# A change to a kernel

A Trainium2 kernel in raw Bass. Each change is traced through the code before it is run; then its result is given, and at the end why.

## The inputs

From the reference program:

~~~python
D_MODEL = 1024
BATCH = 1
SEQ = 256
DEPTH = 1
DEC_BATCH = 8
DEC_SEQ = 1
PAST_LEN = 1024
PAGE_SIZE = 128
GDN_HEADS = 8
GDN_DK = 128
GDN_DV = 128
CONV_WIDTH = 4
GDN_CHUNK = 64
GDN_QK_W = GDN_HEADS * GDN_DK
GDN_V_W = GDN_HEADS * GDN_DV
CONV_DIM = 2 * GDN_QK_W + GDN_V_W
MLA_HEADS = 8
Q_LORA = 512
KV_LORA = 512
QK_NOPE = 128
QK_ROPE = 64
V_HEAD = 128
MLA_V_W = MLA_HEADS * V_HEAD
ROPE_THETA = 10000.0
Q_BLOCK = 128
ATTN_SCALE = (QK_NOPE + QK_ROPE) ** -0.5
N_EXPERTS = 32
TOP_K = 4
D_EXPERT = 1024
SWIGLU_LIMIT = 7.0
SWIGLU_ALPHA = 1.702
EXPERT_BLOCK = 128
NORM_EPS = 1e-6
IN_SIZES = (CONV_DIM, GDN_V_W, GDN_HEADS, GDN_HEADS, Q_LORA, KV_LORA, QK_ROPE, D_MODEL, D_MODEL)
IN_COLS = CONV_DIM + GDN_V_W + 2 * GDN_HEADS + Q_LORA + KV_LORA + QK_ROPE + 2 * D_MODEL
kernel_name = 'hybrid_gdn_mla_moe_adaln_step'
~~~

The reference program's inputs, by name, type and shape:

~~~text
x_prompt: float32 [1, 256, 1024]
x_sample: float32 [8, 1, 1024]
c_prompt: float32 [1, 1024]
c_sample: float32 [8, 1024]
cache_kv: float32 [1, 80, 128, 512]
cache_pe: float32 [1, 80, 128, 64]
state_ssm: float32 [1, 8, 8, 128, 128]
state_conv: float32 [1, 8, 3, 3072]
page_table: int32 [8, 8]
norm_mix_w: float32 [1, 1024]
norm_ffn_w: float32 [1, 1024]
w_ada: float32 [1, 1024, 6144]
b_ada: float32 [1, 6144]
w_in: float32 [1, 1024, 7248]
conv_w: float32 [1, 3072, 4]
A_log: float32 [1, 8]
dt_bias: float32 [1, 8]
gdn_norm_w: float32 [1, 128]
w_o_gdn: float32 [1, 1024, 1024]
q_norm_w: float32 [1, 512]
kv_norm_w: float32 [1, 512]
w_uq: float32 [1, 512, 1536]
w_uk: float32 [1, 8, 512, 128]
w_uv: float32 [1, 8, 512, 128]
w_o_mla: float32 [1, 1024, 1024]
w_out: float32 [1, 1024, 1024]
w_router: float32 [1, 1024, 32]
b_router: float32 [1, 32]
w_gu: float32 [1, 32, 1024, 2048]
b_gu: float32 [1, 32, 2048]
w_dn: float32 [1, 32, 1024, 1024]
b_dn: float32 [1, 32, 1024]
w_ada_final: float32 [1024, 2048]
b_ada_final: float32 [2048]
norm_final_w: float32 [1024]
~~~

## The kernel

This version passes the check below. Parts that the changes do not touch are left out, as marked.

~~~python
from contextlib import ExitStack
import numpy as np
import concourse.bass as bass
from concourse import mybir
F32 = mybir.dt.float32
I32 = mybir.dt.int32
ALU = mybir.AluOpType
ACT = mybir.ActivationFunctionType
AX = mybir.AxisListType.X
AXY = mybir.AxisListType.XY
P = 128
D = 1024
KD = D // P
NPR = 256
NSA = 8
T = NPR + NSA
H = 8
CONVT = 3 * H
RING = 6
# ... lines 20 to 23 left out
ROPE = 64
# ... lines 25 to 31 left out
NX = NJ1 - NE
FAR = 1024.0
LEVELS = 7
QK_V = (slice(0, 2 * H), slice(2 * H, 3 * H))
MOD_PRE = 10
CUM = 320
LAT_BANKS = (6, 7, 2, 3, 6, 7, 4, 5)
L2_BANKS = (4, 5, 6, 7)
VALUE_BANKS = (2, 3, 0, 1)
# ... lines 41 to 48 stand in the diff
C_U = C_FIRST
C_STR, C_PERM = C_U + P, C_U + 2 * P
C_LEV = C_PERM + P
C_COS = C_LEV + LEVELS * P
C_SIN = C_COS + T
C_NEG = C_SIN + T
C_IOTA = C_NEG + 384
C_J = C_IOTA + SLOT
C_J64 = C_J + NJ1
# ... lines 58 to 63 left out
S_NMIX, S_NFFN, S_NFIN = 0, 8, 16
S_NQ, S_NKV, S_NGDN = 24, 28, 32
S_BADA = 33
S_ALOG = S_BADA + 64
# ... lines 68 to 70 left out
S_WSM = S_CW + CONVT * 4
WSM = 16 + ROPE + 32
S_CT = S_WSM + KD * WSM
NSMALL = S_CT + KD * 32
ADA, QKV, ADA2, SSM, ZZ, CQ, CKV, UQN, UQR, UV, UK, UKT = 0, 4, 10, 22, 24, 26, 27, 28, 29, 30, 31, 32
KV_AT = (UKT + 1, UKT + 7, UKT + 13, UKT + 19)
OG, GA, GB = KV_AT[0] + 4, KV_AT[1] + 4, KV_AT[2] + 4
UV2 = KV_AT[3] + 4
OM, WO = UV2 + 1, UV2 + 3
# ... lines 80 to 86 stand in the diff
def build_program(nc, t):
    ctx = ExitStack()
    with ctx:
        def sb(name, shape, dt=F32):
            return ctx.enter_context(nc.sbuf_tensor(name, shape, dt))
        def sem(name):
            return ctx.enter_context(nc.semaphore(name))
        ring = [sb(f"ring{i}", [P, CH]) for i in range(RING)]
        con = sb("con_sb", [P, NCONST])
        small = sb("small_sb", [P, NSMALL])
        xT = sb("xT_sb", [P, KD, T])
        hT = sb("hT", [P, KD, T])
        mod = sb("mod", [P, 64, 9])
        regA = sb("regA", [P, CONVT * T])
        regB = sb("regB", [P, H, T])
        samp = regB[:, 0:3, :].rearrange("p a b -> p (a b)")[:, 0:CONVT * 32].rearrange("p (m j b) -> p m j b", m=CONVT, j=4)
# ... lines 103 to 105 left out
        bank = [banks[:, i, :] for i in range(8)]
# ... lines 107 to 110 left out
        before = con[:, C_STR:C_STR + P]
# ... lines 112 to 115 left out
        cT = small[:, S_CT:S_CT + KD * 32].rearrange("p (k c) -> p k c", k=KD)
        wsm = small[:, S_WSM:S_WSM + KD * WSM].rearrange("p (k c) -> p k c", k=KD)
        convw = small[:, S_CW:S_CW + CONVT * 4].rearrange("p (m j) -> p m j", j=4)
        qkvT = regA[:, :].rearrange("p (m t) -> p m t", t=T)
        oG = regB
        def cut(reg, at, *shape):
# ... lines 122 to 124 left out
            v = reg[:, at:at + n]
# ... lines 126 to 134 left out
        rsb = cut(regC, 2900, 2, T)
        modA = cut(regC, 2300, KD, 9)
        convp = sb("convp", [P, CONVT, 3])
        smt = cut(regC, 2500, 2, CONVT, NSA)
# ... lines 139 to 162 left out
        blocks = ((slice(0, BL), slice(0, BL)), (slice(BL, P), slice(BL, P)))
# ... lines 164 to 236 left out
        ahead_half = hT[:, :, :].rearrange("p k t -> p (k t)")[:, 0:CH // 2]
# ... lines 238 to 244 left out
        x32 = cut(regC, 0, CONVT, 32)
# ... lines 246 to 256 left out
        slot_in = [sem(f"slot_in{i}") for i in range(RING)]
        dve_line = sem("dve_line")
        act_line = sem("act_line")
        root_ready = sem("root_ready")
# ... lines 261 to 263 left out
        mod_evac = sem("mod_evac")
        mod_row = sem("mod_row")
        mod_turned = sem("mod_turned")
        h_ready = sem("h_ready")
        proj_ready = sem("proj_ready")
# ... lines 269 to 282 left out
        def stage(name):
            if name not in names:
                names[name] = sem(name)
            return names[name]
        once_steps = {
            "pe_steps": ("ab_made", "cum_ready", "oss_turned", "kpe_ready", "kpe_turned", "qlat_ready", "ltok_ready", "os_ready", "shw_ready", "os_turned", "shl_ready", "logits", "cols", "lg_ready"),
            "act_steps": ("qk_sig", "v_sig", "x32_ready", "krow_copied", "kpe_copied", "osr_copied", "os_copied", "shrow_copied"),
            "dve_steps": ("upad_zero", "qk_silu", "v_silu", "cum_read", "kpe_rot", "shw_biased", "lT_copied", "sdiag_ready", "rsc_ready", "v8_ready", "e1h_ready", "m1_ready", "items_ready"),
            "pool_steps": ("x32_zero",),
        }
        def once(name):
            for line, steps in once_steps.items():
                if name in steps:
                    return stage(line), steps.index(name) + 1
        block = ctx.enter_context(nc.Block())
        used = {}
# ... lines 299 to 305 stand in the diff
            used[ZZ + i] = (stage("z_ready"), 4 * (i + 1))
        used[CQ] = (stage("lat_ready"), 4)
        used[CKV] = (stage("lat_ready"), 8)
        used[UQN] = (stage("q_ready"), 8)
        used[UQR] = (stage("q_ready"), 12)
        used[UK] = (stage("kn_ready"), 8)
        used[UV] = (stage("vt_ready"), 4)
        used[UKT] = once("qlat_ready")
        for b in range(NSA):
            used[kv_chunk(b, 0)] = (stage("st_ready"), b // 4 + 1)
            used[kv_chunk(b, 1)] = (stage("ol_ready"), b // 4 + 1)
        used[UV2] = once("os_ready")
        for i in range(2):
            used[OG + i] = (stage("out_ready"), 4 * (i + 1))
            used[GA + i] = (stage("out_ready"), 8 + 4 * (i + 1))
            used[GB + i] = (stage("out_ready"), 16 + 4 * (i + 1))
            used[OM + i] = (stage("out_ready"), 24 + 4 * (i + 1))
            used[WO + i] = (stage("out_ready"), 32 + 4 * (i + 1))
        arrive = {}
        count = [0] * RING
        for n in range(NCH):
            count[n % RING] += 16 * (PAGES if n in KV_OF else 1)
            arrive[n] = count[n % RING]
        moe_base = list(count)
        def weights(pe, n):
            pe.wait_ge(slot_in[n % RING], arrive[n])
            return ring[n % RING][:, :].rearrange("p (k c) -> p k c", c=512)
        pe_mm = nc.tensor.matmul
# ... lines 334 to 339 left out
        def chunk_k(n, m, k):
            return ring[n % RING][:, k * 512 + m * P:k * 512 + (m + 1) * P]
# ... lines 342 to 362 left out
        SROW = slice(64, 64 + NSA)
        GROW = slice(64, 64 + NSA + 1)
        tok_tiles = ((0, slice(0, P)), (1, slice(0, P)), (2, SROW))
# ... lines 366 to 381 left out
        def moe_loads(sp):
            def load(c, e):
                if c < 4:
                    src = wgu[bass.ds(e, 1), :, CH * c:CH * (c + 1)].rearrange("a p n -> p (a n)")
                    sp.dma_start(ring[c][:, :], src).then_inc(slot_in[c], 16)
                else:
                    src = wdn[bass.ds(e, 1), c - 4, :, :].rearrange("a p n -> p (a n)")
                    sp.dma_start(ring[c][:, :], src).then_inc(slot_in[c], 16)
            for c in range(RING):
                sp.wait_ge(*used[NCH - RING + c])
# ... lines 392 to 399 left out
            def later_chunks(j, e):
                for c in range(1, RING):
# ... lines 402 to 413 left out
            sp.dma_start(ring[1][:, CH // 2:CH], wgu[1, :, CH + CH // 2:2 * CH]).then_inc(slot_in[1], 16)
            for c in range(2, RING):
# ... lines 416 to 428 left out
        def moe_tensor(pe, more_gates, more_selections, more_products):
            def gather_tile(i, r, first):
                for y in range(2):
                    mm = pe_mm(bank[2][SLOT * y:SLOT * (y + 1), :], lhsT=self_[r, i, :],
                               rhs=h2tok[r, i, 4 * y:4 * y + 4, :].rearrange("p k c -> p (k c)"),
                               start=first, stop=(i == 1), skip_group_check=True)
                return mm
            def gather_prompt():
                for i in range(2):
                    mm = gather_tile(i, slice(0, P), False)
                mm.then_inc(gathered, 1)
            def turn_gathered(first, last):
                for q in range(first, last):
                    mm = pe.transpose(bank[3][:, P * q:P * (q + 1)], gtok[:, P * q:P * (q + 1)], ident)
                return mm
            def scatter(j):
                pe.wait_ge(ytok_copied, j + 1)
                pe.wait_ge(selT_copied, j + 1)
                for q in range(4):
# ... lines 448 to 450 left out
                    for y in range(2):
                        r = slice(SLOT * y, SLOT * (y + 1))
# ... lines 453 to 461 left out
            def item(j):
                pe.wait_ge(hg_ready, j + 1)
                for c in range(4):
                    if isinstance(j, int) and j == 1 and c == 0:
                        pe.wait_ge(inputs_in, 96)
                    elif isinstance(j, int) or c > 0:
                        pe.wait_ge(slot_in[c], j * 16 + (moe_base[c] + 16))
                    else:
                        pe.wait_ge(slot_in[c], j * 16 + moe_base[c])
                    for kk in range(2):
# ... lines 472 to 475 left out
                        for x in range(4):
                            mm = pe_mm(bank[x // 2][SLOT * (x % 2):SLOT * (x % 2 + 1), :],
                                       lhsT=hg[:, k % 4, SLOT * (k // 4):SLOT * (k // 4 + 1)],
                                       rhs=weights_k[:, HALF * x:HALF * (x + 1)],
                                       start=(k == 0), stop=False, skip_group_check=True)
# ... lines 481 to 490 left out
                for x in range(4):
                    u, y = x // 2, x % 2
                    mm = pe_mm(bank[u][SLOT * y:SLOT * (y + 1), :], lhsT=pick[NE * u:NE * (u + 1), :],
                               rhs=brow[NE * u:NE * (u + 1), HALF * y:HALF * (y + 1)], start=False, stop=True, skip_group_check=True)
# ... lines 495 to 511 left out
                for m in range(8):
                    c = 4 + m // 4
                    if m % 4 == 0:
                        pe.wait_ge(slot_in[c], j * 16 + (moe_base[c] + 16))
# ... lines 516 to 519 left out
                    for y in range(2):
                        mm = pe_mm(bank[5][SLOT * y:SLOT * (y + 1), :], lhsT=actT[:, m % 4, SLOT * (m // 4):SLOT * (m // 4 + 1)],
                                   rhs=ring[c][:, D * (m % 4) + HALF * y:D * (m % 4) + HALF * (y + 1)],
                                   start=(m == 0), stop=(m == 7), skip_group_check=True)
# ... lines 524 to 530 left out
            for q in range(4):
                if q == 3:
                    pe.wait_ge(stage("x2_ready"), 2)
                for y in range(2):
                    r = slice(SLOT * y, SLOT * (y + 1))
                    mm = pe_mm(bank[LAST_BANKS[q] + y][:, 0:T], lhsT=ytok[r, P * q:P * (q + 1)], rhs=selT[r, :], start=True, stop=True)
                mm.then_inc(scattered, 1)
        def moe_scalar(act):
# ... lines 539 to 543 left out
            def item(j):
                act.wait_ge(gmin_ready, j + 1)
                A(sgm[:, :], gmn[:, :], ACT.Sigmoid, scale=1.702).then_inc(sig_ready, 1)
# ... lines 547 to 560 left out
        def moe_vector(dve, further_blocks):
# ... lines 562 to 574 left out
            choose(slice(0, 1)).then_inc(sel_new, 1)
            further_blocks()
            def item(j):
# ... lines 578 to 586 left out
                for i, r in tok_tiles:
                    ins = V.tensor_scalar(selg[r, i, :, :], iota[r, :].unsqueeze(1).to_broadcast([r.stop - r.start, 2, SLOT]),
# ... lines 589 to 603 left out
        ssm_view = [ring[(SSM + i) % RING][:, :].rearrange("p (h b v) -> p h b v", h=4, b=NSA) for i in range(2)]
        @block.sync
        def _(sp):
            sp.dma_start(small[:, 0:S_WSM], t["small"][:, 0:S_WSM]).then_inc(inputs_in, 16)
            sp.dma_start(small[:, S_CT:NSMALL], t["small"][:, S_CT:NSMALL]).then_inc(inputs_in, 16)
            sp.dma_start(xT[:, :, :], t["xT"]).then_inc(inputs_in, 16)
            sp.dma_start(con[:, 0:C_FIRST], t["con"][:, 0:C_FIRST]).then_inc(inputs_in, 16)
            phys = {}
            def read_pages(samples):
                for b in samples:
                    phys[b] = [sp.value_load(pages_sb[0:1, b * PAGES + i:b * PAGES + i + 1], min_val=0, max_val=NPHYS - 1) for i in range(PAGES)]
            def load_rotary(b):
                if b >= 4:
                    sp.wait_ge(stage("pe_used"), b - 3)
                for i in range(PAGES):
# ... lines 619 to 627 stand in the diff
                if n == KV_AT[0]:
                    sp.wait_ge(stage("rest_in"), 48)
                    read_pages(range(4))
                elif n == OG + 1:
                    read_pages((4, 5))
                elif n == KV_AT[1]:
                    load_rotary(4)
                    load_rotary(5)
                elif n == GA:
                    read_pages((6, 7))
                elif n == KV_AT[2]:
                    load_rotary(6)
                    load_rotary(7)
                if n >= RING:
                    sp.wait_ge(*used[n - RING])
                    if SSM <= n - RING < SSM + 2:
                        sp.wait_ge(stage("oss_ready"), n - RING - SSM + 1)
                dst = ring[n % RING]
                if n in KV_OF:
# ... lines 647 to 650 left out
                        sp.wait_ge(stage("ssmp_stored"), 16)
                    for i in range(PAGES):
                        sp.dma_start(dst[:, 512 * i:512 * i + 512], src[bass.ds(phys[b][i], 1), :, :].rearrange("a p c -> p (a c)")
                                     ).then_inc(slot_in[n % RING], 16)
                    if what == 0 and b < 4:
                        load_rotary(b)
                elif n == UQR:
                    sp.dma_start(dst[:, 0:2048], t["wpre"][wp_index(n), :, 0:2048]).then_inc(slot_in[n % RING], 16)
# ... lines 659 to 669 stand in the diff
        def _(pe):
            pe.wait_ge(inputs_in, 64)
            pe.wait_ge(sq_ready, 1)
            for k in range(KD):
                mm = pe_mm(bank[4][:, 0:T], lhsT=ones, rhs=hT[:, k, :], start=(k == 0), stop=(k == KD - 1))
            mm.then_inc(ss_ready, 1)
            def idle_products(b, n):
                for i in range(n):
# ... lines 678 to 681 left out
            def modulate(i, b):
                n = ada_chunk(i)
                weights(pe, n)
                for k in range(KD):
                    for q in range(4):
                        mm = pe_mm(bank[b][32 * q:32 * q + 32, 0:P], lhsT=cT[:, k, :], rhs=chunk_k(n, q, k),
                                   start=(k == 0), stop=(k == KD - 1))
                mm.then_inc(mod_ready, 1)
# ... lines 690 to 723 stand in the diff
                        mm = pe.transpose(bank[6][0:b - a, 16 * i:16 * i + 16], rsb[0:2 * H, 1, a:b], ident[0:2 * H, 0:2 * H])
                    mm.then_inc(ab_ready, 1)
                if m == 2 * H + 4:
                    pe.wait_ge(l2sq, 2 * H)
                    for i in range(2 * H):
                        mm = pe_mm(group_sum(i, slice(0, NPR)), lhsT=row_sum(i // 4, 4), rhs=sqb[:, i, :], start=(i < 4), stop=(i >= 2 * H - 4),
                                   skip_group_check=True)
                    mm.then_inc(l2ss, 1)
                if m == 2 * H + 5:
                    pe.wait_ge(l2sq, 2 * H + 1)
                    for i in range(2 * H):
# ... lines 735 to 741 stand in the diff
                for k in range(KD):
                    mm = pe_mm(bank[m % 4][:, 0:T], lhsT=chunk_k(n, m % 4, k), rhs=hT[:, k, :],
                               start=(k == 0), stop=(k == KD - 1))
                mm.then_inc(proj_ready, 1)
            def spread(i):
                if i >= 4:
                    pe.wait_ge(l2done, i - 3)
                r = slice(32 * (i % 4), 32 * (i % 4) + 4)
                pe_mm(bank[L2_BANKS[i % 4]][:, 0:T], lhsT=ident[r, 32 * (i % 4) + i // 4:32 * (i % 4) + i // 4 + 1].to_broadcast([4, P]),
                      rhs=rsb[r, 0, :], start=True, stop=True).then_inc(l2ss, 1)
# ... lines 752 to 757 left out
            pe.wait_ge(proj_evac, CONVT)
            modulate(4, 0)
            modulate(5, 1)
            turn_mod(4, 2)
            spreads(4)
            pe.wait_ge(mod_row, 5)
            modulate(6, 0)
            turn_mod(5, 3)
            spreads(8)
            pe.wait_ge(mod_row, 6)
            modulate(7, 1)
            pe.wait_ge(mod_evac, 5)
            turn_mod(6, 2)
            spreads(12)
            pe.wait_ge(mod_row, 7)
            modulate(8, 0)
            pe.wait_ge(mod_evac, 6)
            turn_mod(7, 3)
# ... lines 776 to 782 left out
            pe.wait_ge(mod_row, 8)
            modulate(9, 1)
            pe.wait_ge(mod_evac, 7)
            turn_mod(8, 2)
            for c in range(2):
                tok = slice(c * P, (c + 1) * P)
                def products(g):
# ... lines 790 to 792 left out
                    if g == 1 and c == 0:
                        pe.wait_ge(mod_evac, MOD_PRE)
                    for i in range(4):
                        h = 4 * g + i
                        mm = pe_mm(bank[b0][:, i * P:(i + 1) * P], lhsT=g_tok[:, c, h:h + 1].to_broadcast([P, P]), rhs=upto, start=True, stop=True)
                    mm.then_inc(stage("gd_prod"), 1)
                    for i in range(4):
                        h = 4 * g + i
                        pe_mm(bank[b0 + 1][:, i * P:(i + 1) * P], lhsT=beta_tok[:, c, h:h + 1].to_broadcast([P, P]), rhs=ident, start=True, stop=True)
                    if g == 0 and c == 0:
                        pe.wait_ge(mod_evac, 8)
                        turn_mod(9, 3)
# ... lines 805 to 823 left out
                def block_products(out, left, right):
                    for i in range(4):
                        for rows, cols in blocks:
                            s = slice(i * BL, (i + 1) * BL)
# ... lines 828 to 833 left out
                for i in range(MOD_GDN):
                    modulate(first + i, 4 + i)
                for g in range(2):
                    turn_mod(first + g, 7, P * g)
# ... lines 838 to 840 left out
                turn_mod(first + 2, 7, P * 2)
                for lv in range(1, LEVELS - 1):
# ... lines 843 to 847 left out
                    for g in range(2):
# ... lines 849 to 856 left out
                        if lv == 1 and g == 1:
                            pe.wait_ge(mod_evac, first + MOD_GDN)
# ... lines 859 to 875 left out
                for g in range(2):
                    pe.wait_ge(stage("x_done"), updated(c, LEVELS - 1, 0, g))
                    for i in range(4):
                        s = slice(i * P, (i + 1) * P)
                        mm = pe_mm(bank[4 + g][:, s], lhsT=XTf[:, g, s], rhs=VB[:, g, s], start=True, stop=True)
                    if c == 1:
                        for i in range(4):
                            s = slice(i * P, (i + 1) * P)
# ... lines 884 to 961 left out
            for h in range(H):
                mm = pe_mm(bank[3][32 * (h % 4):32 * (h % 4) + 2, 0:T], lhsT=row_sum(h // 4, 2), rhs=oM[:, h, :], start=(h < 4), stop=(h >= 4),
                           skip_group_check=True)
# ... lines 965 to 1007 left out
            for m in range(12):
                n = UQN if m < 8 else UQR
                pe.wait_ge(slot_in[n % RING], arrive[n])
# ... lines 1011 to 1027 left out
            pe.wait_ge(slot_in[UV % RING], arrive[UV])
            wv = ring[UV % RING][:, :].rearrange("p (c n) -> p c n", c=LORA)
            for i in VALUE_BANKS:
# ... lines 1031 to 1033 left out
                if i == 2:
                    pe.wait_ge(root_ready, 5)
# ... lines 1036 to 1040 left out
            pe.wait_ge(slot_in[UK % RING], arrive[UK])
# ... lines 1042 to 1050 left out
            pe.wait_ge(slot_in[UKT % RING], arrive[UKT])
# ... lines 1052 to 1068 left out
            def new_scores(q):
                bs = range(4 * q, 4 * q + 4)
                for b in bs:
                    half = slice(ROPE * (b % 4 // 2), ROPE * (b % 4 // 2 + 1))
# ... lines 1073 to 1083 left out
            for h in range(H + 1):
                if h < H:
                    s = bank[h % 2]
                    pe.wait_ge(stage("kn_evac"), h + 1)
                    half = slice(64 * (h % 2), 64 * (h % 2) + 64)
# ... lines 1089 to 1093 left out
                    pe_mm(s[:, P:384], lhsT=qpeT[half, h // 2, P:NPR], rhs=kpeT[half, 0:NPR], start=False, stop=True).then_inc(stage("pa_scores"), 1)
# ... lines 1095 to 1123 left out
            def logits(y):
                pe.wait_ge(stage("normed"), NORM_STEPS + 1 + 4 * (y + 1))
# ... lines 1126 to 1157 left out
            for q in range(2):
# ... lines 1159 to 1162 left out
                for b in bs:
                    pe.wait_ge(slot_in[kv_chunk(b, 0) % RING], arrive[kv_chunk(b, 0)])
                for y in range(2):
                    for k in range(LORA):
                        for b in bs:
                            r = group_of(b, H)
                            kt = ring[kv_chunk(b, 0) % RING][:, :].rearrange("p (g c s) -> p g c s", g=PAGES, c=LORA)
                            mm = pe_mm(bank[y][r, :], lhsT=qlatT[:, k, b, :], rhs=kt[:, 4 * y:4 * y + 4, k, :],
                                       start=False, stop=(k == LORA - 1), skip_group_check=True)
# ... lines 1172 to 1181 left out
                for b in bs:
                    pe.wait_ge(slot_in[kv_chunk(b, 1) % RING], arrive[kv_chunk(b, 1)])
                for g in range(PAGES):
                    for b in bs:
                        r = slice(32 * (b % 4), 32 * (b % 4) + 32)
                        pe_mm(bank[6][r, :], lhsT=pT[:, g, r], rhs=ring[kv_chunk(b, 1) % RING][:, 512 * g:512 * (g + 1)],
                              start=(g == 0), stop=False, skip_group_check=True)
                for b in bs:
                    r = slice(32 * (b % 4), 32 * (b % 4) + 32)
                    mm = pe_mm(bank[6][r, :], lhsT=pT9[0:NSA, r], rhs=lat_tok[0:NSA, :], start=False, stop=True, skip_group_check=True)
# ... lines 1192 to 1200 left out
            pe.wait_ge(slot_in[UV2 % RING], arrive[UV2])
            pe.wait_ge(stage("ol_copied"), 2)
            wv2 = ring[UV2 % RING][:, :].rearrange("p (c n) -> p c n", c=LORA)
            for g in range(2):
                for k in range(LORA):
                    for j in range(4):
                        h = 4 * g + j
                        mm = pe_mm(bank[0][32 * j:32 * j + NSA, P * g:P * (g + 1)], lhsT=olat[:, k, h, :], rhs=wv2[:, k, h * P:(h + 1) * P],
                                   start=(k == 0), stop=(k == LORA - 1), skip_group_check=True)
            mm.then_inc(once("os_ready")[0], 1)
            for k in range(KD):
                pe_mm(bank[2][0:NSA + 1, 0:NE], lhsT=mod[:, 24 + k, :], rhs=wsm[:, k, 16 + ROPE:WSM], start=(k == 0), stop=(k == KD - 1))
            for k in range(KD):
                mm = pe_mm(bank[1 + 2 * (k // 4)][0:NSA + 1, P * (k % 4):P * (k % 4 + 1)], lhsT=mod[:, 24 + k, :], rhs=ident, start=True, stop=True)
# ... lines 1215 to 1222 left out
            def turn_early(i, ks):
                a, b = tiles[i]
                for k in ks:
                    mm = pe_mm(bank[turned[i, 0]][:, k * P:(k + 1) * P], lhsT=hT[:, k, a:b], rhs=ident, start=True, stop=True)
                return mm
            def turn_late(i):
                a, b = tiles[i]
                for k in range(4):
                    mm = pe.transpose(bank[turned[i, 1]][:, k * P:(k + 1) * P], hT[:, 4 + k, a:b], ident)
# ... lines 1232 to 1237 left out
            pe.wait_ge(root_ready, 6)
# ... lines 1239 to 1249 left out
            for y in range(2):
                b = (4, 7)[y]
                pe_mm(bank[b][GROW, :], lhsT=sdiag[0:NSA + 1, :], rhs=shrow[0:NSA + 1, 512 * y:512 * (y + 1)], start=True, stop=False,
                      skip_group_check=True)
                for k in range(4):
                    mm = pe_mm(bank[b][SROW, k * P:(k + 1) * P], lhsT=hT[:, 4 * y + k, NPR:T], rhs=ident, start=False, stop=True,
                               skip_group_check=True)
                mm.then_inc(stage("h2_turned"), 1)
            pe.wait_ge(stage("sel_ready"), 1)
            last = sel[0:NSA, 2, :]
# ... lines 1260 to 1269 left out
            pe_mm(bank[7][0:NE, 0:1], lhsT=last, rhs=ones[0:NSA, 0:1], start=False, stop=True).then_inc(stage("route"), 1)
            def more_gates():
                pe.wait_ge(stage("sel_ready"), 2)
                for i, (a, b) in enumerate(tiles):
                    pe.transpose(bank[6][0:NE, a:b], gate[0:b - a, i, :], ident[0:b - a, 0:b - a])
                    pe_mm(bank[6][SLOT:SLOT + NE, a:b], lhsT=gate[0:b - a, i, :], rhs=ident[0:b - a, 0:b - a], start=True, stop=True,
                          skip_group_check=True)
                pe_mm(bank[4][SROW, 0:NE], lhsT=ident[0:NSA, 0:NSA], rhs=gate[0:NSA, 2, :], start=True, stop=True).then_inc(stage("route"), 1)
            def more_selections():
# ... lines 1279 to 1285 left out
                pe_mm(bank[5][0:NE, NPR:T], lhsT=last, rhs=before[0:NSA, 0:NSA], start=False, stop=True).then_inc(stage("route"), 1)
# ... lines 1287 to 1306 left out
            mm.then_inc(ss_ready, 1)
        @block.scalar
        def _(act):
            line = [0]
            def link(ins):
                line[0] += 1
                ins.then_inc(act_line, 1)
                act.wait_ge(act_line, line[0])
# ... lines 1315 to 1324 stand in the diff
            act.wait_ge(*once("upad_zero"))
            root(rsb[:, 0, :], bank[4][:, 0:T], 1.0 / D).then_inc(root_ready, 1)
            def mod_rows(i, b):
                act.wait_ge(mod_ready, i + 1)
                if i >= 2:
# ... lines 1330 to 1339 stand in the diff
                A(smt[:, 1, r, :], smt[:, 0, r, :], ACT.Sigmoid).then_inc(once(("qk_sig", "v_sig")[part])[0], 1)
            act.wait_ge(stage("rest_in"), 48)
            for m in range(CONVT + 1):
                if m < CONVT:
                    act.wait_ge(proj_ready, m + 1)
                    if m >= 3:
                        act.wait_ge(conv_done, m - 2)
                    elif m == 0:
# ... lines 1348 to 1369 left out
                if m == 2 * H + 4:
                    act.wait_ge(l2ss, 2)
                    A(rsb[:, 0, :], bank[5][:, 0:T], ACT.Sqrt, scale=1.0, bias=con[:, C_EPS:C_EPS + 1]).then_inc(root_ready, 1)
            mod_rows(4, 0)
            sample_sigmoid(1)
            mod_rows(5, 1)
            link(A(gsc[:, 2, :, :], gsc[:, 1, :, :], ACT.Abs))
            link(A(gsc[:, 2, :, :], gsc[:, 2, :, :], ACT.Exp, scale=-1.0))
            link(A(gcol[:, 0, :], small[:, S_ALOG:S_ALOG + 8], ACT.Exp))
            mod_rows(6, 0)
            A(gsc[:, 2, :, :], gsc[:, 2, :, :], ACT.Ln, bias=1.0).then_inc(ab_act, 1)
            mod_rows(7, 1)
            mod_rows(8, 0)
            decays = [0]
            def decay(n):
                for i in range(decays[0], decays[0] + n):
                    g, r = i // 32, i % 32
                    if r == 0:
                        act.wait_ge(stage("egB_ready"), 1)
                        act.wait_ge(slot_in[(SSM + g) % RING], arrive[SSM + g])
                    S = ssm_view[g][:, r // NSA, r % NSA, :]
                    ins = A(S, S, ACT.Copy, scale=egB[:, i:i + 1])
# ... lines 1392 to 1399 left out
            def scaled_copy(out, b, columns):
                for i in range(4):
                    s = slice(i * P, (i + 1) * P)
                    ins = A(out[:, s], bank[b][:, s], ACT.Copy, scale=columns[:, i:i + 1])
# ... lines 1404 to 1406 left out
            mod_rows(9, 1)
            act.wait_ge(l2done, 2 * H)
            decay_columns(0)
            for c in range(2):
                for g in range(2):
                    b0 = 4 - 4 * g
                    act.wait_ge(stage("gd_prod"), 4 * c + 2 * g + 1)
                    for i in range(4):
                        s = slice(i * P, (i + 1) * P)
                        ins = A(LTm[:, g, s], bank[b0][:, s], ACT.Relu, scale=-1.0, bias=gcol[:, 0, 4 * g + i:4 * g + i + 1])
                    link(ins)
                    A(Aqk[:, g, :], LTm[:, g, :], ACT.Exp, scale=-1.0).then_inc(stage("dec_done"), 1)
                    if c == 1:
                        A(qg[:, g, :], bank[b0][:, :], ACT.Exp).then_inc(stage("eg_done"), 1)
                for i in range(MOD_GDN):
                    mod_rows(MOD_PRE + MOD_GDN * c + i, 4 + i)
# ... lines 1423 to 1426 left out
                for lv in range(1, LEVELS):
# ... lines 1428 to 1439 left out
                    elif lv in (3, 4):
# ... lines 1441 to 1462 left out
            def gate_z(first, last):
                for m in range(first, last):
# ... lines 1465 to 1473 left out
            A(ors[:, :], bank[3][:, 0:T], ACT.Sqrt, scale=1.0 / P, bias=con[:, C_EPS:C_EPS + 1]).then_inc(root_ready, 1)
# ... lines 1475 to 1480 left out
            def latent_root(w):
                act.wait_ge(stage("lss"), w + 1)
                root(mrs[:, w, :], bank[2 + w][:, 0:T], 1.0 / (LORA * P)).then_inc(root_ready, 1)
# ... lines 1484 to 1511 left out
            for h in range(H + 1):
# ... lines 1513 to 1518 left out
                if h < H:
# ... lines 1520 to 1523 left out
                    A(mp[h % 2][:, 0:P], msc[h % 2][:, 0:P], ACT.Exp, bias=st[:, 2:3], scale=SCALE, accum_out=st[:, 4:5])
                    A(mp[h % 2][:, P:384], msc[h % 2][:, P:384], ACT.Exp, bias=st[:, 3:4], scale=SCALE, accum_out=st[:, 5:6]).then_inc(stage("pa_exp"), 1)
# ... lines 1526 to 1541 left out
            def evacuate(first, last):
                for m in range(first, last):
# ... lines 1544 to 1547 left out
                    elif m < 16:
# ... lines 1549 to 1553 left out
            for q in range(2):
                act.wait_ge(stage("s_max"), q + 1)
                st = sstat[:, q, :]
                A(ps_[q][:, 1024:1032], ps_[q][:, 1024:1032], ACT.Exp, bias=st[:, 2:3], scale=SCALE, accum_out=st[:, 4:5])
                A(ps_[q][:, 0:1024].rearrange("p (y s) -> p y s", y=2), banks[:, 0:2, :], ACT.Exp, bias=st[:, 2:3], scale=SCALE,
# ... lines 1559 to 1586 left out
            root(mrs2[:, :], bank[6][:, 0:T], 1.0 / D).then_inc(root_ready, 1)
            act.wait_ge(stored, 64)
            act.wait_ge(*once("rsc_ready"))
            for n, (i, y, b, r, scale) in enumerate(((0, 0, 0, slice(0, P), 0), (1, 0, 1, slice(0, P), 1), (0, 1, 2, slice(0, P), 0),
                                                     (1, 1, 3, slice(0, P), 1), (2, 0, 4, GROW, 3), (2, 1, 7, GROW, 3))):
                act.wait_ge(stage("h2_turned"), n + 1)
                A(h2tok[r, i, :, 64 * y:64 * y + 64], bank[b][r, :].rearrange("p (x k) -> p k x", k=KD), ACT.Copy,
                  scale=rsc[r, scale:scale + 1]).then_inc(stage("h2_copied"), 1)
            act.wait_ge(*once("v8_ready"))
            for i in range(3):
                A(ex[:, i, :], lg[:, i, :], ACT.Exp, bias=rst[:, 0, i:i + 1]).then_inc(stage("route_exp"), 1)
# ... lines 1598 to 1605 left out
            root(mrs2[:, 0:NPR], bank[6][:, 0:NPR], 1.0 / D).then_inc(root_ready, 1)
            act.wait_ge(stage("normed"), FFN_STEPS + 2)
            root(mrs2[:, NPR:T], mrs2[:, NPR:T], 1.0 / D).then_inc(root_ready, 1)
            for m in range(KD):
                act.wait_ge(stage("normed"), FFN_STEPS + m + 3)
                A(yout[:, m, 0:NPR], yout[:, m, 0:NPR], ACT.Identity, bias=mod[:, 48 + m, 0:1]).then_inc(stage("modulated"), 1)
        @block.vector
        def _(dve):
            line = [0]
            V = nc.vector
            def link(ins):
                line[0] += 1
                ins.then_inc(dve_line, 1)
                dve.wait_ge(dve_line, line[0])
            def normalised(r, x, out, rs):
                dve.wait_ge(root_ready, (1, 6, 7)[r])
                link(V.reciprocal(rs, rs))
                for k in range(KD):
                    V.tensor_tensor(out[:, k, :], x[:, k, :], rs, ALU.mult).then_inc(stage("normed"), 1)
# ... lines 1625 to 1643 stand in the diff
            link(V.memset(rsb[:, :, :], 0.0))
# ... lines 1645 to 1660 stand in the diff
                for j in range(4):
                    dst = smt[:, 0, r, :] if j == 0 else smt[:, 1, r, :]
                    link(V.tensor_tensor(dst, samp[:, r, j, :], convw[:, r, j:j + 1].to_broadcast([P, n, NSA]), ALU.mult))
                    if j:
                        ins = V.tensor_tensor(smt[:, 0, r, :], smt[:, 0, r, :], smt[:, 1, r, :], ALU.add)
                        if j < 3:
                            link(ins)
                        else:
# ... lines 1669 to 1674 left out
            for m in range(CONVT + 1):
                if m < CONVT:
# ... lines 1677 to 1686 left out
                if m == 2:
                    dve.wait_ge(ab_ready, 1)
                    dve.wait_ge(dve_line, line[0])
                    for i, n in ((0, P), (1, P), (2, NSA)):
                        link(V.tensor_copy(gsc[0:n, 0, i, :], bank[6][0:n, 16 * i:16 * i + 8]))
                        ins = V.tensor_tensor(gsc[0:n, 1, i, :], bank[6][0:n, 16 * i + 8:16 * i + 16], small[0:n, S_DT:S_DT + 8], ALU.add)
# ... lines 1693 to 1700 left out
                if m == 2 * H + 5:
                    dve.wait_ge(root_ready, 2)
                    V.reciprocal(rsb[:, 0, :], rsb[:, 0, :]).then_inc(stage("l2_rs"), 1)
            sample_conv(1)
            for i in range(2 * H):
# ... lines 1706 to 1708 left out
                if i == 3:
                    sample_silu(1)
                    mod_bias(4, 2)
                if i == 11:
                    mod_bias(5, 3)
                if i == H - 1:
# ... lines 1715 to 1718 left out
                    V.scalar_tensor_tensor(g_tok[:, :, :], gsc[:, 1, :, :], -1.0, gcol[:, 0, :].unsqueeze(1).to_broadcast([P, 3, H]),
                                           ALU.mult, ALU.mult).then_inc(bg_done, 1)
                    dve.wait_ge(bg_done, 1)
                    V.tensor_tensor(bgm[0:NSA, :].rearrange("p (h b) -> p h b", h=H), ident[0:NSA, 0:NSA].unsqueeze(1).to_broadcast([NSA, H, NSA]),
                                    g_tok[0:NSA, 2, :].unsqueeze(2).to_broadcast([NSA, H, NSA]), ALU.mult).then_inc(stage("bgm_ready"), 1)
            mod_bias(6, 2)
            link(V.tensor_tensor(levels[:, 0:LEVELS - 1, 0:BL], levels[:, 0:LEVELS - 1, 0:BL], levels[:, 0:LEVELS - 1, BL:P], ALU.add))
            link(V.tensor_tensor(identc[:, :], ident[:, 0:BL], ident[:, BL:P], ALU.add))
            mod_bias(7, 3)
# ... lines 1728 to 1737 left out
            def half_row(v):
                return v.unsqueeze(1).to_broadcast([P, 4, BL])
            def col(v):
                return v.unsqueeze(2).to_broadcast([P, 4, P])
            def row(v):
                return v.unsqueeze(1).to_broadcast([P, 4, P])
# ... lines 1744 to 1747 left out
            mod_bias(8, 2)
            mod_bias(9, 3)
            for c in range(2):
                tok = slice(c * P, (c + 1) * P)
# ... lines 1752 to 1776 left out
                V.tensor_tensor(mod[:, 4 * first:4 * (first + MOD_GDN), :],
                                bank[7][:, 0:MOD_GDN * P].rearrange("p (m c) -> p m c", c=32)[:, :, 0:9],
                                small[:, S_BADA + 4 * first:S_BADA + 4 * (first + MOD_GDN)].unsqueeze(2).to_broadcast([P, 4 * MOD_GDN, 9]),
                                ALU.add).then_inc(mod_evac, MOD_GDN)
# ... lines 1781 to 1864 left out
            dve.wait_ge(root_ready, 3)
# ... lines 1866 to 1868 left out
            for h in range(H):
                dve.wait_ge(stage("on_spread"), h + 1)
                V.scalar_tensor_tensor(oG[:, h, :], oG[:, h, :], small[:, S_NGDN:S_NGDN + 1], bank[(0, 1, 4, 5)[h % 4]][:, 0:T], ALU.mult, ALU.mult).then_inc(stage("on_rs"), 1)
# ... lines 1872 to 1878 left out
            def normalise_latents(w):
                dve.wait_ge(root_ready, 4 + w)
                link(V.reciprocal(mrs[:, w, :], mrs[:, w, :]))
                for i in range(LORA):
                    v = (cqT, latT)[w][:, i, :]
                    nw = (S_NQ, S_NKV)[w] + i
# ... lines 1885 to 1936 left out
            V.tensor_tensor(shw[0:NSA + 1, :], bank[2][0:NSA + 1, 0:NE], small[0:NSA + 1, S_BR:S_BR + NE], ALU.add).then_inc(once("shw_biased")[0], 1)
# ... lines 1938 to 1957 left out
            for m in range(KD):
# ... lines 1959 to 1965 left out
                V.tensor_tensor(hT[:, m, NPR:T], xT[:, m, NPR:T], modA2[:, m, 1:9], ALU.mult).then_inc(stage("normed"), 1)
            dve.wait_ge(*once("logits"))
            V.tensor_copy(lT[:, :], bank[7][:, 0:T]).then_inc(once("lT_copied")[0], 1)
            dve.wait_ge(root_ready, 6)
# ... lines 1970 to 2004 left out
            def further_blocks():
# ... lines 2006 to 2010 left out
                V.tensor_tensor(gate[:, :, :], ex[:, :, :], rst[:, 3, :].unsqueeze(2).to_broadcast([P, 3, NE]), ALU.mult).then_inc(stage("sel_ready"), 1)
# ... lines 2012 to 2068 left out
            dve.wait_ge(stage("normed"), FFN_STEPS + 1)
            y_s = yout[:, :, NPR:T]
            dve.wait_ge(ss_ready, 3)
            V.tensor_reduce(mrs2[:, NPR:T], bank[7][:, 0:KD * NSA].rearrange("p (k b) -> p b k", k=KD), AX, ALU.add).then_inc(stage("normed"), 1)
            dve.wait_ge(root_ready, 7)
            link(V.reciprocal(mrs2[:, 0:NPR], mrs2[:, 0:NPR]))
            dve.wait_ge(root_ready, 8)
            link(V.reciprocal(mrs2[:, NPR:T], mrs2[:, NPR:T]))
            for m in range(KD):
                V.scalar_tensor_tensor(yout[:, m, 0:NPR], xT[:, m, 0:NPR], modA2[:, m, 0:1], mrs2[:, 0:NPR],
                                       ALU.mult, ALU.mult).then_inc(stage("normed"), 1)
# ... lines 2080 to 2083 left out
                if m == 2:
                    V.tensor_tensor(y_s, y_s, mod[:, 48:56, 1:9], ALU.add).then_inc(h_ready, 1)
        @block.gpsimd
        def _(pool):
            pool.wait_ge(h_ready, 1)
            pool.wait_ge(silu_done, CONVT)
            pool.wait_ge(*once("v_silu"))
            pool.wait_ge(proj_evac, CONVT)
# ... lines 2092 to 2097 left out
            for i in range(2):
                pool.wait_ge(stage("snew"), 4 * i + 4)
                pool.dma_start(t["o_ssms"][i, :, :], ring[(SSM + i) % RING][:, :]).then_inc(stage(f"ssm_stored{i}"), 16)
# ... lines 2101 to 2111 left out
def wp_index(n):
    if n < SSM:
        return n
    return n - 2 - sum(c < n for c in KV_OF)
def lay_out(i):
# ... lines 2117 to 2124 left out
    half = np.zeros((P, 2048), f)
# ... lines 2126 to 2128 left out
    wpre = np.concatenate([
# ... lines 2130 to 2166 left out
    small = np.empty((P, NSMALL), f)
# ... lines 2168 to 2227 left out
~~~

## The check

Each version is built for the chip and then run in the instruction-level simulator with its race detector on. The run must end, and the outputs must be finite and agree with the reference within bounds. A version can fail by a data race, a semaphore race, a deadlock, NaN or inf, wrong values, a read of memory that it has not written, or a refusal by the build. The simulator fills memory that was never written with NaN and refuses most reads of bytes that still belong to an earlier tile.

## Change 1, to the kernel above

~~~diff
--- before.py
+++ after.py
@@ -41,8 +41,10 @@
 MOD_GDN = 3
 DECAY_PARTS = ((0, 0, 0, 0, 5, 5, 12), (12, 0, 0, 5, 5, 5, 15))
 LX_BANK, P2_BANK, P3_BANK = 4, 6, 0
-ACT_K = 5
-NORM_STEPS = 1 + 2 * KD - ACT_K
+MIX_STEPS = 4
+NORM_STEPS = 15
+MOD_AT = (0, 2, 1, 3) + tuple(range(4, 16))
+EARLY = (0, 2, 4, 1, 3)
 FFN_STEPS = NORM_STEPS + 1 + KD
 C_ID, C_ONE, C_EPS = 0, 128, 256
 C_FIRST = C_EPS + 1
@@ -80,7 +82,11 @@
 NCH = WO + 2
 assert NCH % RING == 0
 def ada_chunk(i):
-    return ADA + i if i < 4 else ADA2 + i - 4
+    return (0, 1, 3, 4)[i] if i < 4 else ADA2 + i - 4
+def qkv_chunk(i):
+    return QKV + i if i else 2
+def source(n):
+    return EARLY[n] if n < len(EARLY) else n
 def kv_chunk(b, what):
     return KV_AT[2 * (b // 4) + what] + b % 4
 KV_OF = {kv_chunk(b, what): (b, what) for b in range(NSA) for what in range(2)}
@@ -299,7 +305,7 @@
         for i in range(16):
             used[ada_chunk(i)] = (mod_ready, i + 1)
         for i in range(6):
-            used[QKV + i] = (proj_ready, 4 * (i + 1))
+            used[qkv_chunk(i)] = (proj_ready, 4 * (i + 1))
         for i in range(2):
             used[SSM + i] = (stage(f"ssm_stored{i}"), 16)
         for i in range(2):
@@ -619,9 +625,8 @@
                     sp.dma_start(peT[b % 4][:, P * i:P * i + P], t["peT"][bass.ds(phys[b][i], 1), :, :].rearrange("a p c -> p (a c)")
                                  ).then_inc(stage(f"pe_in{b % 4}"), 16)
             for n in range(NCH):
-                if n == QKV:
+                if n == QKV + 1:
                     sp.dma_start(small[:, S_WSM:S_CT], t["small"][:, S_WSM:S_CT]).then_inc(stage("y_stored"), 16)
-                if n == QKV + 1:
                     sp.dma_start(con[:, C_FIRST:NCONST], t["con"][:, C_FIRST:NCONST]).then_inc(stage("rest_in"), 16)
                     sp.dma_start(samp[:, :, :, :], t["convT"]).then_inc(stage("rest_in"), 16)
                     sp.dma_start(pages_sb[:, :], t["pages"]).then_inc(stage("rest_in"), 16)
@@ -659,11 +664,11 @@
                 elif SSM <= n < SSM + 2:
                     sp.dma_start(dst[:, :], t["ssm"][n - SSM, :, :]).then_inc(slot_in[n % RING], 16)
                 else:
-                    sp.dma_start(dst[:, :], t["wpre"][wp_index(n), :, :]).then_inc(slot_in[n % RING], 16)
+                    sp.dma_start(dst[:, :], t["wpre"][wp_index(source(n)), :, :]).then_inc(slot_in[n % RING], 16)
             moe_loads(sp)
             sp.wait_ge(h_ready, 2)
             for first, last in ((0, 4), (4, 7), (7, KD)):
-                sp.wait_ge(stage("modulated"), ACT_K + last)
+                sp.wait_ge(stage("modulated"), MIX_STEPS + last)
                 sp.dma_start(t["o_y"][:, first:last, :], yout[:, first:last, :]).then_inc(stage("y_stored"), 16)
             sp.wait_ge(stage("y_stored"), 64)
         @block.tensor
@@ -690,34 +695,44 @@
             def turn_mod(i, b, at=0):
                 pe.wait_ge(mod_row, i + 1)
                 pe.transpose(bank[b][:, at:at + P], mrow[:, i % 2, :], ident).then_inc(mod_turned, 1)
-            for i in range(5):
-                if i < 4:
-                    if i >= 2:
-                        pe.wait_ge(mod_row, i - 1)
-                    modulate(i, i % 2)
-                if i >= 1:
-                    if i >= 3:
-                        pe.wait_ge(mod_evac, i - 2)
-                    turn_mod(i - 1, 2 + (i - 1) % 2)
+            def mixed(k):
+                if k % 4 < 2:
+                    pe.wait_ge(stage("modulated"), 2 * (k // 4) + k % 4 + 1)
+                    pe.wait_ge(stage("normed"), 10 + 4 * (k // 4))
+                elif k < 7:
+                    pe.wait_ge(stage("normed"), 9 + k + k // 4)
+                else:
+                    pe.wait_ge(h_ready, 1)
+            def first_columns(ks):
+                weights(pe, qkv_chunk(0))
+                for k in ks:
+                    mixed(k)
+                    for m in range(4):
+                        mm = pe_mm(bank[m][:, 0:T], lhsT=chunk_k(qkv_chunk(0), m, k), rhs=hT[:, k, :], start=(k == 0), stop=(k == KD - 1))
+                        if k == KD - 1:
+                            mm.then_inc(proj_ready, 1)
+            def gate_rows(ks):
+                for k in ks:
+                    mm = pe_mm(bank[4][0:2 * H, 0:T], lhsT=wsm[:, k, 0:2 * H], rhs=hT[:, k, :], start=(k == 0), stop=(k == KD - 1))
+                return mm
+            for i in range(4):
+                if i >= 2:
+                    pe.wait_ge(mod_evac, i - 1)
+                modulate(i, 7 - i % 2)
+                turn_mod(i, 7 - i % 2, P)
+                if i == 1:
+                    first_columns(range(4))
+            pe.wait_ge(root_ready, 1)
+            pe.wait_ge(stage("y_stored"), 16)
+            gate_rows(range(4))
+            first_columns(range(4, KD))
+            gate_rows(range(4, KD)).then_inc(once("ab_made")[0], 1)
             def group_sum(i, cols):
                 return bank[5][32 * (i % 4):32 * (i % 4) + 4, cols]
             def row_sum(i, rows=2 * H):
                 return con[:, C_COL + 2 * H - 1 - i:C_COL + 2 * H - 1 - i + rows]
-            def small_projection(out, weights_of, r):
-                for k in range(KD):
-                    if k < ACT_K:
-                        pe.wait_ge(stage("modulated"), r * ACT_K + k + 1)
-                    else:
-                        pe.wait_ge(stage("normed"), r * NORM_STEPS + 1 + KD + k - ACT_K + 1)
-                    pe_mm(out[:, 0:NPR], lhsT=weights_of(k), rhs=hT[:, k, 0:NPR], start=(k == 0), stop=(k == KD - 1), skip_group_check=True)
-                pe.wait_ge(h_ready, r + 1)
-                for k in range(KD):
-                    mm = pe_mm(out[:, NPR:T], lhsT=weights_of(k), rhs=hT[:, k, NPR:T], start=(k == 0), stop=(k == KD - 1), skip_group_check=True)
-                return mm
-            pe.wait_ge(stage("y_stored"), 16)
-            small_projection(bank[7][0:2 * H, 0:T], lambda k: wsm[:, k, 0:2 * H], 0).then_inc(once("ab_made")[0], 1)
-            for m in range(CONVT):
-                if m == 1:
+            for m in range(4, CONVT):
+                if m == 5:
                     pe.wait_ge(stage("rest_in"), 48)
                     pe.wait_ge(stage("abT_copied"), 1)
                     for i, (a, b) in enumerate(((0, P), (P, NPR), (NPR, T))):
@@ -735,7 +750,7 @@
                         mm = pe_mm(group_sum(i, slice(NPR, T)), lhsT=row_sum(i // 4, 4), rhs=sq_s[:, i, :], start=(i < 4), stop=(i >= 2 * H - 4),
                                    skip_group_check=True)
                     mm.then_inc(l2ss, 1)
-                n = QKV + m // 4
+                n = qkv_chunk(m // 4)
                 weights(pe, n)
                 if m >= 4:
                     pe.wait_ge(proj_evac, m - 3)
@@ -1315,10 +1330,10 @@
             A = nc.scalar.activation
             act.wait_ge(inputs_in, 64)
             A(hT[:, :, :], xT[:, :, :], ACT.Square).then_inc(sq_ready, 1)
-            def modulate_prompt(r, out, sh, A9):
-                for k in range(ACT_K):
-                    act.wait_ge(stage("normed"), r * NORM_STEPS + 1 + (KD if r == 0 else k + 1))
-                    A(out[:, k, 0:NPR], out[:, k, 0:NPR], ACT.Identity, scale=A9[:, k, 0:1], bias=mod[:, sh + k, 0:1]).then_inc(stage("modulated"), 1)
+            def modulate_prompt(half):
+                act.wait_ge(stage("normed"), 9 + 4 * half)
+                for k in (4 * half, 4 * half + 1):
+                    A(hT[:, k, 0:NPR], hT[:, k, 0:NPR], ACT.Identity, scale=modA[:, k, 0:1], bias=mod[:, k, 0:1]).then_inc(stage("modulated"), 1)
             def root(out, sums, scale):
                 return A(out, sums, ACT.Sqrt, scale=scale, bias=con[:, C_EPS:C_EPS + 1])
             act.wait_ge(ss_ready, 1)
@@ -1330,10 +1345,11 @@
                     act.wait_ge(mod_turned, i - 1)
                 A(mrow[:, i % 2, :], bank[b][:, 0:P], ACT.Copy).then_inc(mod_row, 1)
             for i in range(4):
-                mod_rows(i, i % 2)
-            modulate_prompt(0, hT, 0, modA)
+                mod_rows(i, 7 - i % 2)
+                if i % 2:
+                    modulate_prompt(i // 2)
             act.wait_ge(*once("ab_made"))
-            A(rsb[0:2 * H, 1, :], bank[7][0:2 * H, 0:T], ACT.Copy).then_inc(stage("abT_copied"), 1)
+            A(rsb[0:2 * H, 1, :], bank[4][0:2 * H, 0:T], ACT.Copy).then_inc(stage("abT_copied"), 1)
             def sample_sigmoid(part):
                 act.wait_ge(stage("conv_s"), part + 1)
                 r = QK_V[part]
@@ -1625,19 +1641,17 @@
             def norm_scale(sc, nw, A9):
                 V.scalar_tensor_tensor(A9, mod[:, sc:sc + KD, :], 1.0, small[:, nw:nw + KD].unsqueeze(2).to_broadcast([P, KD, 9]),
                                        ALU.add, ALU.mult).then_inc(stage("normed"), 1)
-            def modulate_rest(r, out, sh, A9):
-                dve.wait_ge(stage("normed"), r * NORM_STEPS + 1 + KD)
-                for k in range(ACT_K, KD):
-                    V.tensor_scalar(out[:, k, 0:NPR], out[:, k, 0:NPR], A9[:, k, 0:1], mod[:, sh + k, 0:1], ALU.mult, ALU.add).then_inc(stage("normed"), 1)
-                link(V.tensor_tensor(out[:, :, NPR:T], out[:, :, NPR:T], A9[:, :, 1:9], ALU.mult))
-                dve.wait_ge(stage("normed"), (r + 1) * NORM_STEPS)
-                dve.wait_ge(stage("modulated"), (r + 1) * ACT_K)
-                V.tensor_tensor(out[:, :, NPR:T], out[:, :, NPR:T], mod[:, sh:sh + KD, 1:9], ALU.add).then_inc(h_ready, 1)
-                dve.wait_ge(h_ready, r + 1)
-            def norm_mod(r, x, out, sc, sh, nw, rs, A9):
-                norm_scale(sc, nw, A9)
-                normalised(r, x, out, rs)
-                modulate_rest(r, out, sh, A9)
+            def modulate_rest(half):
+                r = slice(4 * half, 4 * half + 4)
+                V.scalar_tensor_tensor(modA[:, r, :], mod[:, 8 + r.start:8 + r.stop, :], 1.0,
+                                       small[:, S_NMIX + r.start:S_NMIX + r.stop].unsqueeze(2).to_broadcast([P, 4, 9]),
+                                       ALU.add, ALU.mult).then_inc(stage("normed"), 1)
+                dve.wait_ge(stage("normed"), 9 + 4 * half)
+                link(V.tensor_tensor(hT[:, r, NPR:T], hT[:, r, NPR:T], modA[:, r, 1:9], ALU.mult))
+                V.tensor_tensor(hT[:, r, NPR:T], hT[:, r, NPR:T], mod[:, r, 1:9], ALU.add).then_inc(stage("normed"), 1)
+                for k in (r.start + 2, r.start + 3):
+                    V.tensor_scalar(hT[:, k, 0:NPR], hT[:, k, 0:NPR], modA[:, k, 0:1], mod[:, k, 0:1], ALU.mult, ALU.add
+                                    ).then_inc(h_ready if k == KD - 1 else stage("normed"), 1)
             dve.wait_ge(inputs_in, 64)
             link(V.memset(upad[:, :, 0:3], 0.0))
             link(V.memset(gsc[:, :, :, :], 0.0))
@@ -1645,16 +1659,18 @@
             V.memset(bank[5][:, 0:T], 0.0).then_inc(once("upad_zero")[0], 1)
             def mod_bias(i, b, at=0):
                 dve.wait_ge(mod_turned, i + 1)
-                V.tensor_tensor(mod[:, 4 * i:4 * i + 4, :], bank[b][:, at:at + P].rearrange("p (m c) -> p m c", c=32)[:, :, 0:9],
-                                small[:, S_BADA + 4 * i:S_BADA + 4 * i + 4].unsqueeze(2).to_broadcast([P, 4, 9]),
+                c = 4 * MOD_AT[i]
+                V.tensor_tensor(mod[:, c:c + 4, :], bank[b][:, at:at + P].rearrange("p (m c) -> p m c", c=32)[:, :, 0:9],
+                                small[:, S_BADA + c:S_BADA + c + 4].unsqueeze(2).to_broadcast([P, 4, 9]),
                                 ALU.add).then_inc(mod_evac, 1)
             dve.wait_ge(*once("upad_zero"))
             normalised(0, xT[:, :, :], hT[:, :, :], rsb[:, 0, :])
             for i in range(4):
-                mod_bias(i, 2 + i % 2)
-            dve.wait_ge(mod_evac, 4)
-            norm_scale(8, S_NMIX, modA[:, :, :])
-            modulate_rest(0, hT[:, :, :], 0, modA[:, :, :])
+                mod_bias(i, 7 - i % 2, P)
+                if i % 2:
+                    dve.wait_ge(mod_evac, i + 1)
+                    modulate_rest(i // 2)
+            dve.wait_ge(h_ready, 1)
             def sample_conv(part):
                 r = QK_V[part]
                 n = r.stop - r.start
~~~

### Trace

1. Hunks in order.
 - Constants: `ACT_K` goes; `MIX_STEPS = 4`, `NORM_STEPS = 15`, `MOD_AT`, `EARLY`; `FFN_STEPS` becomes 24.
 - `ada_chunk`, `qkv_chunk`, `source`: ring chunk numbering and the `wpre` index.
 - `used`: `qkv_chunk(i)` against `proj_ready`.
 - SP: the `S_WSM` load moves to n == 5; `source(n)` selects the weights; the last waits use `MIX_STEPS`.
 - PE: modulation chunks in banks 7 and 6, `first_columns` in banks 0 to 3, `gate_rows` in bank 4, new waits in `mixed`; the projection loop starts at m = 4 and the gate transposes move to m == 5.
 - ACT: `modulate_prompt(half)`, mod rows from banks 7/6, gate copy from bank 4.
 - DVE: `modulate_rest(half)`, `mod_bias` with `MOD_AT`, halves interleaved; semaphores `normed`, `modulated`, `h_ready`, `mod_evac`.

2. Chunk numbering. `ada_chunk` gives 0, 1, 3, 4; `qkv_chunk(0)` is 2 and the others are 5 to 9, so 0 to 9 are each named once. `source` sends n = 0, 1, 2, 3, 4 to 0, 2, 4, 1, 3. Chunk 1 therefore holds modulation chunk 2 (columns 8 to 11), chunk 2 holds projection chunk 0, chunk 3 holds modulation chunk 1, chunk 4 modulation chunk 3. `c = 4 * MOD_AT[i]` gives 0, 8, 4, 12 for i = 0 to 3, which agrees with those weights, and the bias slice uses the same c.

3. Ring reuse. Chunk 6 waits `used[0] = (mod_ready, 1)`, chunk 7 `(mod_ready, 2)`, chunk 8 `used[2] = (proj_ready, 4)`, chunk 9 `(mod_ready, 3)`, chunk 10 `(mod_ready, 4)`. Chunks 0 to 5 load without a wait, so the PE's head has all its weights. `small` gate weights are issued at n = 5 and give `y_stored` 16; three output stores bring it to the final 64. Nothing blocks here.

4. Banks 7 and 6. i = 0 writes bank 7 columns 0:128; ACT copies them and raises `mod_row`; the PE waits `mod_row` and transposes into columns 128:256; DVE reads them in `mod_bias(i, 7 - i % 2, P)`. Does `modulate(2, 7)` collide with that DVE read? `pe.wait_ge(mod_evac, i - 1)` at i = 2 asks for 1, which DVE raises at the end of that read; i = 3 asks for 2 for bank 6. The Trainium skill's PSUM page forbids two engines on one bank and quadrant at once, and these waits keep them apart. The rows in `mrow[:, i % 2, :]` are protected by `mod_turned >= i - 1`.

5. Banks 0 to 4. `first_columns` opens one group per bank, and the modulation between its two calls uses banks 7 and 6, so no `start` clears an open group. Bank 4 held the sum of squares; `pe.wait_ge(root_ready, 1)` stands before `gate_rows`, after ACT's read. The gate group stays open in bank 4 while `first_columns(range(4, KD))` writes other banks. Closed.

6. The DVE count of `normed`. `normalised` raises it once per k for 8 tiles: 8. `modulate_rest(0)`: the scale operation makes 9, the sample addition 10, k = 2 makes 11, k = 3 makes 12. `modulate_rest(1)`: scale 13, sample addition 14, k = 6 makes 15, and k = 7 goes to `h_ready` by `h_ready if k == KD - 1 else stage("normed")`. The total is 15, equal to `NORM_STEPS`. The inner wait `9 + 4 * half` asks for 9 and 13, both reached by the scale operation just before it. `modA` is thus finished before it is used, and ACT's `modulate_prompt` waits on the same values.

7. The inputs of the scale and shift. At i = 1 DVE waits `mod_evac` 2, with columns 0:4 and 8:12 written; half 0 reads exactly `mod[:, 8:12]` and `mod[:, 0:4]`. At i = 3, with 4 raised, half 1 reads 12:16 and 4:8. ACT's four modulations raise `modulated` to 4, matching `MIX_STEPS`. The prompt columns written by ACT (k = 0, 1, 4, 5) and DVE (k = 2, 3, 6, 7) are disjoint.

8. Now the PE's waits in `mixed(k)` against that count.
 - k = 0, 1: `modulated` 1, 2 and `normed` 10: the sample addition of half 0. Correct.
 - k = 2: `9 + 2 + 0 = 11`; k = 3: `9 + 3 + 0 = 12`. Both equal the count of the tile's own operation.
 - k = 4, 5: `modulated` 3, 4 and `normed` 14. Correct.
 - k = 6: `k % 4` is 2, so the first branch is not taken; `k < 7` takes `stage("normed"), 9 + k + k // 4`, which is 9 + 6 + 1 = 16.
 - k = 7: `h_ready` 1.
 The tile k = 6 is ready at 15, but the wait asks for 16.

9. Can a sixteenth increment come while the PE waits? In program order on DVE, after half 1 comes `dve.wait_ge(h_ready, 1)`, then the loop over `CONVT`. Step 15 is the last of the mixing phase; later waits such as `NORM_STEPS + 1 + 4 * (y + 1)` place the sixteenth in the FFN normalisation, whose scale comes from modulation columns made by chunks the PE runs after `pe.wait_ge(proj_evac, CONVT)`.

10. Who waits on whom. The PE, in `first_columns(range(4, KD))`, has issued k = 4 and 5 and sits at `normed >= 16`. The four `proj_ready` increments come only at k == 7, and `ab_made` after that. ACT stands at `act.wait_ge(*once("ab_made"))`. DVE's convolution loop depends on ACT's evacuation, which waits for `proj_ready`. Pool's printed block waits for `silu_done` at `CONVT`. SP, after chunk 7, holds chunk 8 at `proj_ready` 4. Some DVE lines of the loop are left out, but an FFN scale there would need modulation columns that the PE has not produced.

11. Remaining places. The PE's move of the gate transposes to m == 5 puts `ab_ready` behind only `rest_in` and `abT_copied`; DVE asks for it at m == 2, after ACT could evacuate the first tiles, so no cycle would arise there. Bank 6 at that point has been read by DVE, as `h_ready` precedes `ab_made`.

12. Weighing. Banks, chunk mapping, `modulated` and `mod_evac` all agree. The one disagreement is `9 + k + k // 4` at k = 6: it asks for 16 of a semaphore that stops at 15. It holds on every schedule and comes before any output. The forecast is a hang, with the PE waiting on `normed` and the other engines waiting on the PE.

Verdict before the run: it deadlocks (chance of passing: 3 in 100).

### Result

The version deadlocked.

~~~text
DeadlockException: Deadlock detected!
simulate(): machine quiescent with 53 timeline(s) still parked — deadlock:
  core 0 I-1844: parked on SemWait { wait: SyncWait { sync_type: semaphore, id: 173, ant_name: Some("normed"), wait_mode: sem_ge_imm, wait_value: Some(16), wait_reg: None }, receive_overhead_ns: 29 }
  core 0 I-5331: parked on SemWait { wait: SyncWait { sync_type: semaphore, id: 138, ant_name: Some("pe_steps"), wait_mode: sem_ge_imm, wait_value: Some(1), wait_reg: None }, receive_overhead_ns: 8 }
  core 0 I-6328: parked on SemWait { wait: SyncWait { sync_type: semaphore, id: 118, ant_name: Some("proj_evac"), wait_mode: sem_ge_imm, wait_value: Some(1), wait_reg: None }, receive_overhead_ns: 7 }
[cut]
~~~

## Trying a fix

Step 8 found it, and step 10 follows the stall. In the message, I-1844 is parked on `normed` at 16, which `9 + k + k // 4` gives at k = 6; I-5331 at `pe_steps` 1 is ACT awaiting `ab_made`, and I-6328 awaits `proj_evac` 1. The list is cut. The repair must ask 11, 12, 15: `9 + k`.

~~~diff
--- before.py
+++ after.py
@@ -701,5 +701,5 @@
                     pe.wait_ge(stage("normed"), 10 + 4 * (k // 4))
                 elif k < 7:
-                    pe.wait_ge(stage("normed"), 9 + k + k // 4)
+                    pe.wait_ge(stage("normed"), 9 + k)
                 else:
                     pe.wait_ge(h_ready, 1)
~~~

With `9 + k` the waits at k = 2, 3 and 6 become 11, 12 and 15, each the count of the `tensor_scalar` that finishes that tile, so the PE goes on to `h_ready` and raises `proj_ready` and `ab_made`. The sample addition of half 1, count 14, comes before 15. The main risk is a second fault hidden behind the stall, such as a left-out line that relies on the old banks or the old count of `normed`; the printed later waits agree with `NORM_STEPS = 15`. Chance of passing: 89 in 100.

The patched version passed the check.

The run confirms that `9 + k` cures the fault: the waits at k = 2, 3 and 6 ask for the counts of their own tiles and add no further order. No part of the change is given up, and no printed place shows the same slip. The try's worry about left-out lines did not come true in the simulator; the patched version was not run on a chip.

## Why change 1 failed

A wait for at least a count can pass only if that many increments can come before anything that depends on the waiter. Which counts can come is read from the code. Before the change, `small_projection` waited for `r * NORM_STEPS + 1 + KD + k - ACT_K + 1`, linear in k, which matched one increment per tile. A chip would hang too (not run): the Trainium skill's page on debugging hangs lists unsatisfiable semaphore waits as a cause.

The trace in hindsight. The forecast was right, and by the true cause. Steps 6 and 8 decided it.

Step 11 is false where it puts the gate transposes "behind only `rest_in` and `abT_copied`". At m = 5 they also follow the whole m = 4 trip, with its `pe.wait_ge(proj_evac, m - 3)` at 1 and its chunk wait. The patched version ends, so the conclusion that no cycle arises there holds.

Steps 9 and 10 leaned on partly left-out DVE lines for where the sixteenth increment falls; the message settles that it never came. The patched version also settles the chunk mapping and bank doubts for the simulator.

To carry over. When a change interleaves increments of one semaphore in halves, list the count after each producer and compare every consumer's formula at each index. Here `k // 4` added one in the second half, although `9 + k` was already right there: ACT's tiles k = 4 and 5 raise no `normed`, and the half's scale and sample addition take their two counts.
